# A change to a kernel

A Trainium2 kernel in raw Bass. Each change is traced through the code before it is run; then its result is given, and at the end why.

## The inputs

From the reference program:

~~~python
D_MODEL = 1024
BATCH = 1
SEQ = 128
DEPTH = 4
DEC_BATCH = 1
DEC_SEQ = 512
PAST_LEN = 128
GRID_W = 64
N_MIXERS = 3
N_HEADS = 16
N_KV_HEADS = 4
HEAD_DIM = D_MODEL // N_HEADS
Q_PER_KV = N_HEADS // N_KV_HEADS
QKV_DIM = (N_HEADS + 2 * N_KV_HEADS) * HEAD_DIM
WINDOW = 128
BLOCK = 128
ROPE_THETA = 10000.0
POOL_WINDOWS = (2, 4, 8, 16)
N_POOL_GROUPS = 4
POOL_GROUP_DIM = D_MODEL // N_POOL_GROUPS
N_FFT_GROUPS = 4
FFT_GROUP_DIM = D_MODEL // N_FFT_GROUPS
D_FF = ((8 * D_MODEL // 3 + 127) // 128) * 128
CONV_W = 3
EPS = 1e-6
NEG_INF = -1e30
N_ATTN_LAYERS = (DEPTH + 2) // 3
N_POOL_LAYERS = (DEPTH + 1) // 3
N_FFT_LAYERS = DEPTH // 3
kernel_name = 'hybrid_diffusion_prefix_trunk_step'
_drawn_inputs = setup_inputs
def setup_inputs(seed: int = 0) -> dict:
    key = jax.random.key(seed)
    ks = jax.random.split(key, 24)
    def nrm(k, shape, scale=1.0):
        return jax.random.normal(k, shape, jnp.float32) * scale
    cache_shape = (DEC_BATCH, N_ATTN_LAYERS, PAST_LEN, N_KV_HEADS, HEAD_DIM)
    return {
        'x_prompt': nrm(ks[0], (BATCH, SEQ, D_MODEL)),
        'x_sample': nrm(ks[1], (DEC_BATCH, DEC_SEQ, D_MODEL)),
        'cache_k': nrm(ks[2], cache_shape),
        'cache_v': nrm(ks[3], cache_shape),
        'c': nrm(ks[4], (DEC_BATCH, D_MODEL)),
        'c_ctx': nrm(ks[5], (D_MODEL,)),
        'norm_mix': 1.0 + nrm(ks[6], (DEPTH, D_MODEL), 0.1),
        'norm_ffn': 1.0 + nrm(ks[7], (DEPTH, D_MODEL), 0.1),
        'ada_w': nrm(ks[8], (DEPTH, D_MODEL, 6 * D_MODEL), 0.5 * D_MODEL ** -0.5),
        'ada_b': nrm(ks[9], (DEPTH, 6 * D_MODEL), 0.02),
        'attn_w_qkv': nrm(ks[10], (N_ATTN_LAYERS, D_MODEL, QKV_DIM), D_MODEL ** -0.5),
        'attn_q_norm': 1.0 + nrm(ks[11], (N_ATTN_LAYERS, HEAD_DIM), 0.1),
        'attn_k_norm': 1.0 + nrm(ks[12], (N_ATTN_LAYERS, HEAD_DIM), 0.1),
        'attn_sink': nrm(ks[13], (N_ATTN_LAYERS, N_HEADS)),
        'attn_w_o': nrm(ks[14], (N_ATTN_LAYERS, N_HEADS * HEAD_DIM, D_MODEL), (N_HEADS * HEAD_DIM) ** -0.5),
        'pool_w': nrm(ks[15], (N_POOL_LAYERS, N_POOL_GROUPS, POOL_GROUP_DIM, POOL_GROUP_DIM), POOL_GROUP_DIM ** -0.5),
        'pool_scale': 1.0 + nrm(ks[16], (N_POOL_LAYERS, D_MODEL), 0.1),
        'fnet_w': nrm(ks[17], (N_FFT_LAYERS, D_MODEL, D_MODEL), D_MODEL ** -0.5),
        'ffn_w_in': nrm(ks[18], (DEPTH, D_MODEL, 2 * D_FF), D_MODEL ** -0.5),
        'ffn_conv_w': nrm(ks[19], (DEPTH, CONV_W, 2 * D_FF), CONV_W ** -0.5),
        'ffn_conv_b': nrm(ks[20], (DEPTH, 2 * D_FF), 0.02),
        'ffn_w_out': nrm(ks[21], (DEPTH, D_FF, D_MODEL), D_FF ** -0.5),
    }
def setup_inputs(seed=0):
    import zlib
    import numpy as np
    out = dict(_drawn_inputs(seed))
    spreads = {}
    factors = {'cache_k': 3.174, 'attn_q_norm': 8.0, 'attn_sink': 8.0, 'ffn_conv_b': 5.079}
    for name, (base, spread) in spreads.items():
        noise = np.random.default_rng([zlib.crc32(name.encode()), seed]).standard_normal(out[name].shape)
        drawn = base * np.exp(spread * noise) if base else spread * noise
        out[name] = __import__('jax').numpy.asarray(drawn.astype(out[name].dtype))
    for name, factor in factors.items():
        out[name] = (out[name] * factor).astype(out[name].dtype)
    return out
~~~

## The kernel

This version passes the check below. Parts that the changes do not touch are left out, as marked.

~~~python
from contextlib import ExitStack
import numpy as np
import concourse.bass as bass
from concourse import mybir
F32 = mybir.dt.float32
F32R = mybir.dt.float32r
ALU = mybir.AluOpType
ACT = mybir.ActivationFunctionType
P = 128
D = 1024
KT = D // P
LAT, CTX = 512, 128
LAT0, CTX0 = 1, 514
NT = 644
NH = NT // 2
DEPTH = 4
KINDS = ("attn", "pool", "fnet", "attn")
HD = 64
# ... lines 19 to 21 left out
HALF = FT // 2
AW = 256
NCH = 6 * D // AW
CT = AW // P
# ... lines 26 to 29 left out
POOL_SPAN = [(max(P * b - REACH, 0), min(P * (b + 1) + REACH, LAT)) for b in range(LAT // P)]
POOL_AT = (0, P + REACH, P + REACH, 2 * P + 3 * REACH, 3 * P + 4 * REACH)
POOL_COLS = 4 * P + 4 * REACH
MIX_UNITS = {"attn": 20, "pool": 0, "fnet": 8}
FFN_UNITS = 2 * (2 * HALF + KT)
# ... lines 35 to 40 stand in the diff
RMS0 = [sum(2 + (10 if k == "attn" else 0) for k in KINDS[:i]) for i in range(DEPTH)]
STREAMS = ((LAT0, LAT, 0), (CTX0, CTX, 1))
class Chain:
    def __init__(self, eng, sem):
        self.eng, self.sem, self.n, self.off = eng, sem, 0, 0
# ... lines 46 to 54 left out
def build(nc, t):
    with ExitStack() as ctx:
        def sb(name, shape, dt=F32, stack=None):
            return (stack or ctx).enter_context(nc.sbuf_tensor(name, shape, dt))
        def sem(name):
            return ctx.enter_context(nc.semaphore(name))
        x = sb("x", [P, KT, NT])
        h_hi = sb("h_hi", [P, KT, NT], F32R)
        h_lo = sb("h_lo", [P, KT, NT], F32R)
        w_raw = [sb(f"w_raw{s}", [P, HALF, P]) for s in range(2)]
        w_hi = [sb(f"w_hi{s}", [P, HALF, P], F32R) for s in range(2)]
# ... lines 66 to 71 stand in the diff
        gains = sb("gains", [P, DEPTH, 2, KT, 2])
        gain_now = sb("gain_now", [P, KT, 2])
        pool_scale = sb("pool_scale", [P, KT, 2])
        pool_gate = sb("pool_gate", [P, KT, 2])
        conv = sb("conv", [P, DEPTH * 2 * FT, 4])
# ... lines 77 to 80 left out
        ones = sb("ones", [P, 1])
        two_heads = sb("two_heads", [P, 2])
        ident = sb("ident", [P, P])
# ... lines 84 to 89 stand in the diff
        with ExitStack() as a:
            sq = [sb(f"sq{s}", [P, NT], F32, a) for s in range(2)]
            sq_sum = sb("sq_sum", [P, NT], F32, a)
# ... lines 93 to 139 left out
        ps = ctx.enter_context(nc.psum_tensor("ps", [P, 8, 512], F32))
        INV_LAT, INV_CTX = 4, 5
        SUMS = slice(256, 266)
        ADA_APART = ps[:, 6, 0:AW], ps[:, 7, 0:CT * ROW_COLS]
# ... lines 144 to 169 left out
        hh_made = sem("hh_made")
        hl_made = sem("hl_made")
        cond_made = sem("cond_made")
# ... lines 173 to 179 stand in the diff
        conv_done = sem("conv_done")
        silu_made = sem("silu_made")
        prod_made = sem("prod_made")
# ... lines 183 to 222 left out
        def explicit(layer, second):
            return KINDS[layer] in ("pool", "fnet") and not second
        def halves(ap):
# ... lines 226 to 231 stand in the diff
        for layer, kind in enumerate(KINDS):
            if kind == "attn":
                a = layer // 3
                units += [(KT, t["w_qkv"], 12 * a + n) for n in range(12)]
                units += [(KT, t["w_o"], KT * a + n) for n in range(KT)]
            elif kind == "fnet":
                units += [(KT, t["w_fnet"], n) for n in range(KT)]
            for half in range(2):
                units += [(KT, t["w_in"], (2 * layer + half) * 2 * HALF + n) for n in range(2 * HALF)]
                units += [(HALF, t["w_out"], (2 * layer + half) * KT + n) for n in range(KT)]
        assert len(units) == UNIT0[DEPTH]
        COND_CONSTS = ((cond_act, "cond"), (pick, "pick"))
        CONSTS = ((ada_bias, "ada_bias"), (gains, "gains"), (pool_scale, "pool_scale"),
# ... lines 245 to 251 left out
        KEYS = ((128, 384), (0, 384), (0, 384), (0, 256), (128, 256))
        BLOCKS = ((1, 2, 3), (0, 1, 2, 3), (0, 1, 2, 3), (0, 1, 3), (1,))
        WORK = [(nb, tile) for nb in range(5) for tile in range(KT)]
        def chunk_of_work(layer, w):
            c = FIRST_CHUNKS + w // 2 - 1
            return c if layer == 0 and w % 2 == 0 and FIRST_CHUNKS <= c < NCH else None
        def out_bank(layer, w):
            return ps[:, 6 + (w % 2 if layer else 0), 0:P]
        block = ctx.enter_context(nc.Block())
        @block.sync
        def _(sp):
            def load_unit(u, par, k, src):
                if not isinstance(u, int) or u >= 2:
                    sp.wait_ge(lo_made, u - 1)
                sp.dma_start(w_raw[par][:, 0:k, :], src).then_inc(raw_in[par], 16)
            def load_units(u0, n):
                for u in range(u0, u0 + n):
                    k, arr, row = units[u]
# ... lines 270 to 277 stand in the diff
                return arr[bass.ds(row, 1)].rearrange("a p (k c) -> p (a k) c", k=k)
            def load_first(c):
                sp.dma_start(first_w[c - 2][:], chunk_rows(c)).then_inc(first_in[c - 2], 16)
            for dst, src in COND_CONSTS:
                sp.dma_start(dst[:], t[src]).then_inc(cond_in, 16)
            sp.dma_start(x[:], t["x"]).then_inc(x_in, 16)
            for c in range(2):
                load_chunk(c, c, chunk_rows(c))
            for c in range(2, 4):
                load_first(c)
            for dst, src in CONSTS:
                sp.dma_start(dst[:], t[src]).then_inc(const_in, 16)
            for c in range(4, 6):
                load_first(c)
# ... lines 292 to 298 stand in the diff
                    load_units(u0, 2)
                    sp.wait_ge(unit_done, u0)
                a = layer // 3
                if kind == "attn":
                    for dst, src in ((rope_cos[:], t["rope_cos"]), (rope_sin[:], t["rope_sin"]),
                                     (band[:], t["band"]), (ck[:], t["cache_k"][a]), (cv[:], t["cache_v"][a])):
                        sp.dma_start(dst, src).then_inc(stage_in, 16)
                elif kind == "fnet":
                    sp.dma_start(tab_raw[:, 0:6, :], t["dft"][4:10].rearrange("k p c -> p k c")).then_inc(tab_in[1], 16)
                    sp.dma_start(ctx_tab[:], t["dft_ctx"]).then_inc(ctx_tab_in, 16)
                for n in range(MIX_UNITS[kind]):
                    if n >= 2:
                        load_units(u0 + n, 1)
                    if layer == 0 and n in (2, 3):
                        load_chunk(FIRST_CHUNKS + n - 2, n % 2, chunk_rows(FIRST_CHUNKS + n - 2))
                    if kind == "attn" and n == 13:
                        sp.wait_ge(qk_ready, 10 * (a + 1))
                        sp.wait_ge(qkv_out, 12 * (a + 1))
                        sp.dma_start(t["new_k"][a], qkv[:, K0:K0 + 2, CTX0:CTX0 + CTX]).then_inc(out_sent, 16)
                        sp.dma_start(t["new_v"][a], qkv[:, V0:V0 + 2, CTX0:CTX0 + CTX]).then_inc(out_sent, 16)
                        if layer == 0:
                            for c in range(FIRST_CHUNKS + 2, NCH):
                                load_chunk(c, c % 2, chunk_rows(c))
                if layer + 1 < DEPTH and KINDS[layer + 1] == "pool":
                    sp.wait_ge(o_done, 40 * (a + 1))
                    sp.dma_start(pool_tab[:], t["pool_tab"]).then_inc(pool_in, 16)
                for half in range(2):
                    ub = u0 + MIX_UNITS[kind] + half * (2 * HALF + KT)
                    up_row = (2 * layer + half) * 2 * HALF
                    if half and layer + 1 < DEPTH and KINDS[layer + 1] == "fnet":
# ... lines 329 to 353 stand in the diff
                sp.dma_start(t["y"][:, o, :], x[:, o, :]).then_inc(out_sent, 16)
            sp.wait_ge(out_sent, 16 * (4 + KT))
        @block.gpsimd
        def _(pool):
# ... lines 358 to 368 left out
            for layer in range(DEPTH):
                for second in (False, True):
                    m = 2 * layer + second
                    for kk in range(1, KT):
# ... lines 373 to 375 left out
                        pool.tensor_tensor(sq_sum[:], sq_sum[:], sq[kk % 2][:], ALU.add).then_inc(sq_added, 1)
                    if KINDS[layer] == "attn" and not second:
# ... lines 378 to 381 left out
                        for w in range(w0, w0 + 40):
                            nb, tile = WORK[w - w0]
                            end = KEYS[nb][1] if nb == 4 else 512
# ... lines 385 to 392 left out
        def _(pe):
            def unit(u, par, k, rhs, ready=None, prior=None, middle=None):
                pe.wait_ge(lo_made, u + 1)
                if prior is None or not isinstance(prior, int) or prior > 0:
                    pe.wait_ge(taken[par], prior)
                for kk in range(k):
                    if middle and kk == k // 2:
                        middle()
                    if ready:
                        ready(kk)
                    b_hi, b_lo = rhs(kk)
                    for n, (w, b) in enumerate(((w_hi, b_hi), (w_hi, b_lo), (w_lo, b_hi))):
                        for hf in range(2):
                            mm = pe.matmul(ps[:, 2 * par + hf, 0:NH], w[par][:, kk, :],
                                           b[:, hf * NH:(hf + 1) * NH],
                                           start=(kk == 0 and n == 0), stop=(kk == k - 1 and n == 2))
                mm.then_inc(unit_done, 1)
            def h_tiles(kk):
# ... lines 411 to 413 left out
            def unit_pair(u, layer, second):
                def tile(s, kk):
# ... lines 416 to 420 left out
                    for n, (w, b) in enumerate(((w_hi, h_hi), (w_hi, h_lo), (w_lo, h_hi))):
                        for hf in range(2):
                            mm = pe.matmul(ps[:, 2 * s + hf, 0:NH], w[s][:, kk, :],
                                           b[:, kk, hf * NH:(hf + 1) * NH],
                                           start=(kk == 0 and n == 0), stop=(kk == KT - 1 and n == 2))
                    if kk == KT - 1:
                        mm.then_inc(unit_done, 1)
# ... lines 428 to 437 left out
            def block_sums(src, sel, cols):
                for tb in range(5):
                    at = TOKEN_BLOCKS[tb]
                    c0 = SUMS.start + 2 * tb
                    mm = pe.matmul(ps[:, INV_CTX, c0:c0 + cols], src[:, at:at + P], sel, start=True, stop=True)
                return mm
            def turn_back(r):
                pe.wait_ge(inv_made, r + 1)
                for tb in range(5):
                    out = ps[:, INV_LAT, tb * P:(tb + 1) * P] if tb < 4 else ps[:, INV_CTX, 0:P]
                    mm = pe.transpose(out, inv_wide[:, tb, :], ident[:])
                mm.then_inc(inv_turned, 1)
# ... lines 450 to 466 left out
            def chunk_turn(c):
                return c // 2 if c < 2 else c // 2 - (FIRST_CHUNKS - 2) // 2
            def ada_multiply(batch, b, par, turn, out=ADA_APART):
                if batch == 0 and b >= 2:
                    weights = first_w[b - 2]
                    pe.wait_ge(first_in[b - 2], 16)
                else:
                    weights = ada_w[par]
                    pe.wait_ge(ada_in[par], turn * 16 + 16)
                first = isinstance(b, int) and b == 0
                if first and batch:
                    pe.wait_ge(ada_row, batch)
                    pe.wait_ge(ada_done, batch)
                for r in range(2):
                    for j in range(4):
                        mm = pe.matmul(out[0][32 * j:32 * j + 32, :],
# ... lines 483 to 489 stand in the diff
                    mm = pe.matmul(out[1][:, n * ROW_COLS:(n + 1) * ROW_COLS], ada_rows[:, n * P:(n + 1) * P],
                                   pick[:], start=True, stop=True)
                mm.then_inc(ada_col, 1)
# ... lines 493 to 495 left out
            for c in range(FIRST_CHUNKS):
                ada_multiply(0, c, c % 2, chunk_turn(c))
            ada_turn(0)
            pe.wait_ge(const_in, 16 * len(CONSTS))
            for layer, kind in enumerate(KINDS):
# ... lines 501 to 504 left out
                if kind == "attn":
# ... lines 506 to 513 left out
                    for v in range(2):
                        if v or a:
                            pe.wait_ge(v_ready, 2 * a + v)
                        for tb in range(5):
                            at = TOKEN_BLOCKS[tb]
                            mm = pe.transpose(ps[:, 6 + tb // 4, (tb % 4) * P:(tb % 4 + 1) * P],
                                              qkv[:, V0 + v, at:at + P], ident[:])
                        mm.then_inc(v_turned, 1)
# ... lines 522 to 526 left out
                    def scores(w):
# ... lines 528 to 532 left out
                        for hd in range(2):
# ... lines 534 to 538 left out
                            mm = pe.matmul(out[:, lo:hi], q, qkv[rows, K0 + ga, first:first + hi - lo],
                                           start=True, stop=True)
                            if nb < 4:
                                mm = pe.matmul(out[:, 384:512], q, ck[rows, ga, :], start=True, stop=True)
                            mm.then_inc(s_done, 1)
                    def turn(w):
                        nb, _ = WORK[w - w0]
                        for hd in range(2):
# ... lines 547 to 551 left out
                            for b in BLOCKS[nb]:
                                mm = pe.transpose(ps[:, 4 + hd, b * P:(b + 1) * P],
                                                  prob[w % 3][:, hd, b * P:(b + 1) * P], ident[:])
                            mm.then_inc(t_done, 1)
                    def values(w):
# ... lines 557 to 561 left out
                        for b in BLOCKS[nb]:
                            for hd in range(2):
                                kv = slice(HD * (2 * ga + hd), HD * (2 * ga + hd + 1))
                                v = cv[:, kv] if b == 3 else v_tok[:, nb - 1 + b, kv]
                                mm = pe.matmul(out_bank(layer, w)[HD * hd:HD * hd + HD, :], v,
                                               probT[w % 2][hd][:, b * P:(b + 1) * P],
                                               start=(b == BLOCKS[nb][0]), stop=(b == BLOCKS[nb][-1]))
                        mm.then_inc(o_done, 1)
# ... lines 570 to 585 left out
                elif kind == "pool":
                    def group_product(n):
                        par, g = n % 2, n // 2
# ... lines 589 to 593 left out
                        for tb in range(5):
                            at = TOKEN_BLOCKS[tb]
                            for kk in range(2):
                                mm = pe.matmul(ps[:, 4 + 2 * par + tb // 4, (tb % 4) * P:(tb % 4 + 1) * P],
                                               h_whole[:, 2 * g + kk, at:at + P], ada_w[0][:, n, kk * P:(kk + 1) * P],
                                               start=(kk == 0), stop=(kk == 1))
                        mm.then_inc(z_done, 1)
                    def pooling(n):
                        par, g = n % 2, n // 2
# ... lines 603 to 608 left out
                        for tb in range(5):
                            t0, t1 = POOL_SPAN[tb] if tb < 4 else (0, CTX)
                            mm = pe.matmul(ps[:, 2 * par + tb // 4, t0:t1], z[par][:, tb * P:(tb + 1) * P],
                                           pool_tab[:, g, POOL_AT[tb]:POOL_AT[tb] + t1 - t0],
                                           start=(tb in (0, 4)), stop=(tb in (3, 4)), skip_group_check=True)
                        mm.then_inc(pool_done, 1)
# ... lines 615 to 619 left out
                else:
                    pe.wait_ge(tabl_made, 2)
                    for g in range(4):
                        for tb in range(5):
# ... lines 624 to 634 left out
                            for kk in range(2):
                                for n, (hx, tab) in enumerate(((h_hi, tab_hi), (h_hi, tab_lo), (h_lo, tab_hi))):
                                    mm = pe.matmul(ps[:, 4 + tb % 4, :], hx[:, 2 * g + kk, at:at + P],
                                                   tab[:, kk, :], start=(kk == 0 and n == 0),
                                                   stop=(kk == 1 and n == 2))
                            mm.then_inc(ft_mm, 1)
# ... lines 641 to 644 left out
                        for c in range(2):
                            if g:
                                pe.wait_ge(ftl_made, 6 * (g - 1) + 4 + c + 1)
                            for tb in range(4):
                                for part in range(2):
                                    col = part * 256 + c * P
                                    for n, (ab, tab) in enumerate(((ab_hi, tab_hi), (ab_hi, tab_lo),
                                                                   (ab_lo, tab_hi))):
                                        pe.matmul(ps[:, 2 * c, :], ab[:, tb, col:col + P],
# ... lines 654 to 656 left out
                            for part in range(2):
                                col = part * 256 + c * P
                                mm = pe.matmul(ps[:, 2 * c + 1, 0:CTX], ab_ctx[:, col:col + P],
                                               ctx_tab[:, part * P:part * P + P], start=(part == 0),
                                               stop=(part == 1))
                            mm.then_inc(ft_mm, 1)
# ... lines 663 to 699 stand in the diff
                            u = i * 2 + (ub + 2 * HALF + 2 + n)
                            unit(u, n, HALF, f_tiles, None, i + (ub + 2 * HALF + 2) // 2)
        @block.scalar
        def _(act):
            def split_hi(u, par, k, turn):
                if not isinstance(u, int) or u >= 2:
                    act.wait_ge(unit_done, u - 1)
                act.wait_ge(raw_in[par], turn * 16 + 16)
                act.activation(w_hi[par][:, 0:k, :], w_raw[par][:, 0:k, :], ACT.Copy).then_inc(hi_made, 1)
# ... lines 709 to 734 left out
            def root(i, done, used, scale, cols):
# ... lines 736 to 738 left out
                act.activation(rms[:, :, 0:cols],
                               ps[:, INV_CTX, SUMS].rearrange("p (b c) -> p b c", c=2)[:, :, 0:cols], ACT.Sqrt,
                               bias=eps[:, 0:1], scale=scale).then_inc(rms_made, 1)
            def gained(layer, second, tiles):
                m = 2 * layer + second
                shift = 24 if second else 0
                for kk in tiles:
# ... lines 746 to 748 left out
                    for at, n, cnd in STREAMS:
                        op = act.activation(h_hi[:, kk, at:at + n], x[:, kk, at:at + n], ACT.Identity,
                                            scale=gain_now[:, kk, cnd:cnd + 1])
# ... lines 752 to 772 left out
            act.activation(cond_act[:], cond_act[:], ACT.Silu).then_inc(cond_made, 1)
# ... lines 774 to 778 left out
            for layer, kind in enumerate(KINDS):
                u0 = UNIT0[layer]
                norm(layer, False, 1 if layer and not explicit(layer, False) else 0)
                if kind == "attn":
# ... lines 783 to 803 left out
                    def exps(w):
# ... lines 805 to 808 left out
                        for hd in range(2):
                            st = stat[:, w % 2, hd, :]
                            act.wait_ge(max_made, 2 * w + hd + 1)
                            act.activation(prob[w % 3][:, hd, lo:hi + 1], prob[w % 3][:, hd, lo:hi + 1], ACT.Exp,
                                           bias=st[:, 1:2], scale=HD ** -0.5,
                                           accum_out=st[:, 2:3]).then_inc(exp_made, 1)
# ... lines 815 to 848 left out
                if kind == "fnet":
# ... lines 850 to 852 left out
                    for g in range(4):
                        for tb in range(5):
                            act.wait_ge(ft_mm, 7 * g + tb + 1)
                            act.activation(ab_hi[:, tb, :] if tb < 4 else ab_ctx[:], ps[:, 4 + tb % 4, :],
                                           ACT.Copy).then_inc(fth_made, 1)
                        for c in range(2):
                            act.wait_ge(ft_mm, 7 * g + 5 + c + 1)
                            act.activation(h_hi[:, 2 * g + c, LAT0:LAT0 + LAT], ps[:, 2 * c, :], ACT.Copy)
                            act.activation(h_hi[:, 2 * g + c, CTX0:CTX0 + CTX], ps[:, 2 * c + 1, 0:CTX],
# ... lines 862 to 864 left out
                if kind != "pool":
                    for n in range(KT):
                        if n == KT - 1:
                            act.wait_ge(unit_done, u0 + MIX_UNITS[kind])
                            gained(layer, True, (0,))
# ... lines 870 to 875 stand in the diff
                    act.wait_ge(taken[par], half_u + 1)
                    act.wait_ge(conv_done, v + 1)
                    act.wait_ge(prod_made, pair + 1)
                    for at, n, cnd in STREAMS:
                        op = act.activation(u_pad[par][:, at + 1:at + 1 + n], scaled[par][:, at:at + n],
                                            ACT.Identity, bias=scaled[par][:, SH0 + cnd:SH0 + cnd + 1])
                    op.then_inc(u_padded, 1)
                    act.wait_ge(u_padded, v + 1)
                    act.wait_ge(cond_made, 1)
                    act.activation(conv_out[par][:], u_pad[par][:, 1:NT + 1], ACT.Identity,
                                   bias=conv[:, v, 3:4] if isint else conv[:, bass.ds(v, 1), 3],
                                   scale=conv[:, v, 1:2] if isint else conv[:, bass.ds(v, 1), 1]
                                   ).then_inc(conv_init, 1)
                    if par == 0:
                        act.wait_ge(conv_done, v + 3)
                        act.activation(gate_act[:], conv_out[0][:], ACT.Silu).then_inc(silu_made, 1)
                for half in range(2):
                    ub = u0 + MIX_UNITS[kind] + half * (2 * HALF + KT)
                    v0 = (2 * layer + half) * 2 * HALF
# ... lines 895 to 923 left out
                if layer + 1 < DEPTH and KINDS[layer + 1] == "fnet":
# ... lines 925 to 927 left out
        def _(dve):
            own = Chain(dve, dve_own)
            def split_lo(u, par, k):
                dve.wait_ge(hi_made, u + 1)
                dve.tensor_tensor(w_lo[par][:, 0:k, :], w_raw[par][:, 0:k, :], w_hi[par][:, 0:k, :].bitcast(F32),
                                  ALU.subtract).then_inc(lo_made, 1)
            def split_next(u):
# ... lines 935 to 944 stand in the diff
                tiles = slice(CT * c0, CT * (c0 + n_chunks))
                dve.tensor_tensor(mods[layer % 2][:, tiles, :].rearrange("p (b n) c -> p b n c", n=CT), cols,
                                  ada_bias[:, layer, tiles, :].rearrange("p (b n) c -> p b n c", n=CT),
                                  ALU.add).then_inc(ada_done, 1)
            def invert(r, cols):
# ... lines 950 to 954 left out
                dve.tensor_copy(inv_wide[:].rearrange("p b (c n) -> p b c n", c=cols),
                                inv_rms[:, :, 0:cols].unsqueeze(3).broadcast_to((P, 5, cols, P // cols))
                                ).then_inc(inv_made, 1)
# ... lines 958 to 964 stand in the diff
                dve.wait_ge(gain_made, m + 1)
                if KINDS[layer] == "pool" and not second:
                    own.link(dve.tensor_tensor(pool_gate[:], md[:, 16:16 + KT, :], pool_scale[:], ALU.mult))
            def gained_low(layer, second, tiles):
                m = 2 * layer + second
                shift = 24 if second else 0
                for kk in tiles:
                    dve.wait_ge(hh_made, KT * m + kk + 1)
                    if kk == 0:
                        dve.tensor_tensor(h_lo[:, :, SH0:NT], mods[layer % 2][:, shift:shift + KT, :],
                                          h_hi[:, :, SH0:NT].bitcast(F32), ALU.subtract)
                    for at, n, cnd in STREAMS:
# ... lines 977 to 981 left out
            def norm(layer, second, first=0):
# ... lines 983 to 993 left out
                dve.tensor_copy(rstd[:, CTX0:CTX0 + CTX], ps[:, INV_CTX, 0:CTX]).then_inc(rstd_made, 1)
# ... lines 995 to 1018 left out
            def rescale(u, par):
                dve.wait_ge(unit_done, u + 1)
                dve.tensor_tensor(halves(scaled[par][:]), product(par), halves(rstd[:]),
                                  ALU.mult).then_inc(taken[par], 1)
            def update(u, par, o, gate):
# ... lines 1024 to 1033 left out
                op.then_inc(taken[par], 1)
            dve.wait_ge(const_in, 16 * len(CONSTS))
            own.link(dve.tensor_scalar(neg_sink[:], sink[:], -1.0, None, ALU.mult))
            dve.tensor_scalar(sink_col[:], sink[:], HD ** 0.5, None, ALU.mult).then_inc(sink_scaled, 1)
# ... lines 1038 to 1041 left out
            for layer, kind in enumerate(KINDS):
# ... lines 1043 to 1057 left out
                if kind == "attn":
# ... lines 1059 to 1061 left out
                    def rotate(i):
# ... lines 1063 to 1076 left out
                        dve.tensor_tensor(lat, lat, swapped[:], ALU.add).then_inc(qk_ready, 1)
# ... lines 1078 to 1087 left out
                    for v in range(2):
# ... lines 1089 to 1091 left out
                        dve.tensor_copy(v_tok[:, 4, v * P:(v + 1) * P], ps[:, 7, 0:P]).then_inc(v_ready, 1)
                    rotate(9)
                    w0 = 40 * a
                    def masked(w):
# ... lines 1096 to 1101 left out
                        for hd in range(2):
                            dve.wait_ge(s_done, 2 * w + hd + 1)
                            st = stat[:, w % 2, hd, :]
                            own.link(dve.tensor_tensor_reduce(
                                out=prob[w % 3][:, hd, lo:hi], in0=ps[:, 2 * (w % 2) + hd, lo:hi],
                                in1=band[:, lo:hi], scale=1.0, scalar=-3e38, op0=ALU.add, op1=ALU.max,
                                accum_out=st[:, 0:1]))
                            head = 8 * ga + 4 * hd + r
                            dve.tensor_scalar(st[:, 1:2], st[:, 0:1], -(HD ** -0.5), neg_sink[:, a, head:head + 1],
                                              ALU.mult, ALU.min).then_inc(max_made, 1)
                    def normed(w):
# ... lines 1113 to 1118 left out
                        for hd in range(2):
                            dve.tensor_scalar(prob[w % 3][:, hd, lo:hi], prob[w % 3][:, hd, lo:hi],
                                              st[:, hd, 5:6], None, ALU.mult).then_inc(p_ready, 1)
# ... lines 1122 to 1138 left out
                    if layer == 0:
                        dve.wait_ge(ada_done, 2)
# ... lines 1141 to 1147 left out
                else:
# ... lines 1149 to 1170 left out
                    else:
                        for g in range(4):
                            if g < 2:
                                normed_tiles(layer, (2 * g + 4, 2 * g + 5))
                            for n in (2 * g, 2 * g + 1):
                                dve.wait_ge(pool_done, n + 1)
                                for at, m, cnd in STREAMS:
                                    op = dve.scalar_tensor_tensor(x[:, n, at:at + m], ps[:, 2 * (n % 2) + cnd, 0:m],
                                                                  gate[:, n, cnd:cnd + 1], x[:, n, at:at + m],
                                                                  ALU.mult, ALU.add)
                                op.then_inc(pool_taken, 1)
                norm(layer, True, 0 if kind == "pool" else 1)
                gate = mods[layer % 2][:, 40:40 + KT, :]
# ... lines 1184 to 1190 stand in the diff
                    split_lo(u + 2, par, k_next)
                    dve.wait_ge(conv_init, v + 1)
                    own.link(dve.scalar_tensor_tensor(conv_out[par][:], u_pad[par][:, 0:NT], cw(0),
                                                      conv_out[par][:], ALU.mult, ALU.add))
                    dve.scalar_tensor_tensor(conv_out[par][:], u_pad[par][:, 2:NT + 2], cw(2), conv_out[par][:],
                                             ALU.mult, ALU.add).then_inc(conv_done, 1)
                    if par == 1:
                        dve.wait_ge(silu_made, pair + 1)
                        dve.wait_ge(conv_done, v + 3)
                        dve.wait_ge(fl_made, pair + 1)
                        dve.tensor_tensor(prod[:], gate_act[:], conv_out[1][:], ALU.mult).then_inc(prod_made, 1)
                        dve.wait_ge(prod_made, pair + 2)
                        if isint:
                            fh, fl = f_hi[:, tile, :], f_lo[:, tile, :]
                        else:
# ... lines 1206 to 1235 stand in the diff
                            gain(layer + 1, False)
# ... lines 1237 to 1242 stand in the diff
    p = np.arange(P)
    tok = np.arange(LAT)
    d = p % HD
# ... lines 1246 to 1254 left out
    for g, w in enumerate(WINDOWS):
        for n, blocks in ((LAT, (0, 1, 3)), (CTX, (4,))):
            src, dst = np.arange(n)[:, None], np.arange(n)[None]
            first, end = np.clip(dst - w // 2, 0, n), np.clip(dst + w - w // 2, 0, n)
            mean = np.where((src >= first) & (src < end), (1.0 / (end - first)).astype(f), f(0)) - (src == dst)
            for b in blocks:
                t0, t1 = POOL_SPAN[b] if b < 4 else (0, CTX)
# ... lines 1262 to 1282 left out
def lay_out(i):
# ... lines 1284 to 1300 left out
    cond[:, :, ROW_COLS - 2] = i["c"][0].reshape(KT, P).T
    cond[:, :, ROW_COLS - 1] = i["c_ctx"].reshape(KT, P).T
    heads = [8 * (tl // 4) + 4 * hd + tl % 4 for tl in range(KT) for hd in range(2)]
    qcols = np.concatenate([np.arange(HD * h, HD * h + HD) for h in heads])
    cols = np.concatenate([np.arange(D + 256, D + 512), np.arange(D, D + 256), qcols])
    pairs = [n for j in range(FT) for n in (j, FT + j)]
    w_in = unit_rows(i["ffn_w_in"], KT).reshape(DEPTH, 2 * FT, P, KT * P)[:, pairs].reshape(-1, P, KT * P)
    conv = np.concatenate([i["ffn_conv_w"], i["ffn_conv_b"][:, None]], 1)
    conv = column(conv)[:, :, :, pairs].transpose(0, 1, 3, 2).reshape(P, DEPTH * 2 * FT, 4)
    head_gain = np.stack([np.tile(i["attn_q_norm"], (1, 2)), np.tile(i["attn_k_norm"], (1, 2))], -1)
    ck = i["cache_k"][0].reshape(2, P, 2, P).transpose(0, 3, 2, 1)
# ... lines 1312 to 1318 stand in the diff
        "w_qkv": unit_rows(i["attn_w_qkv"][:, :, cols], KT),
        "w_o": unit_rows(i["attn_w_o"][:, qcols], KT),
        "w_pool": unit_rows(i["pool_w"][0], 2).transpose(1, 0, 2).reshape(P, KT, 2 * P),
        "w_fnet": unit_rows(i["fnet_w"], KT),
        "w_in": w_in,
        "w_out": unit_rows(i["ffn_w_out"].reshape(DEPTH, 2, HALF * P, D), HALF),
        "conv": conv,
        "head_gain": head_gain.transpose(1, 0, 2),
        "sink": np.broadcast_to(i["attn_sink"], (P, 2, NHEADS)),
        "cache_k": ck,
        "cache_v": i["cache_v"][0].reshape(2, P, 256),
# ... lines 1330 to 1347 left out
~~~

## The check

Each version is built for the chip and then run in the instruction-level simulator with its race detector on. The run must end, and the outputs must be finite and agree with the reference within bounds. A version can fail by a data race, a semaphore race, a deadlock, NaN or inf, wrong values, a read of memory that it has not written, or a refusal by the build. The simulator fills memory that was never written with NaN and refuses most reads of bytes that still belong to an earlier tile.

## Change 1, to the kernel above

~~~diff
--- before.py
+++ after.py
@@ -35,6 +35,7 @@
 FIRST_CHUNKS = 2 * D // AW
 COND_COLS = 62
 ROW_COLS = 32
+TURNS0 = (NCH - FIRST_CHUNKS + 2) // 2
 SH0 = NT - 2
 UNIT0 = [sum(MIX_UNITS[k] + FFN_UNITS for k in KINDS[:i]) for i in range(DEPTH + 1)]
 SQ0 = [sum(2 * KT + (10 if k == "attn" else 0) for k in KINDS[:i]) for i in range(DEPTH)]
@@ -66,6 +67,7 @@
         w_lo = [sb(f"w_lo{s}", [P, HALF, P], F32R) for s in range(2)]
         ada_w = [sb(f"ada_w{s}", [P, KT, AW]) for s in range(2)]
         ada_rows = sb("ada_rows", [P, AW])
+        cond_wide = sb("cond_wide", [P, 2, D])
         cond_act = sb("cond_act", [P, KT, COND_COLS])
         mods = [sb(f"mods{s}", [P, 48, 2]) for s in range(2)]
         ada_bias = sb("ada_bias", [P, DEPTH, 48, 2])
@@ -84,6 +86,7 @@
         pick = sb("pick", [P, ROW_COLS])
         eps = sb("eps", [P, 1])
         u_pad = [sb(f"u_pad{s}", [P, NT + 2]) for s in range(2)]
+        dots = sb("dots", [P, 2, 2])
         rstd = sb("rstd", [P, NT])
         rms = sb("rms", [P, 5, 2])
         inv_rms = sb("inv_rms", [P, 5, 2])
@@ -173,7 +176,9 @@
         ada_in = [sem(f"ada_in{s}") for s in range(2)]
         first_in = [sem(f"first_in{c}") for c in range(2, FIRST_CHUNKS)]
         cond_in = sem("cond_in")
-        ada_mm = sem("ada_mm")
+        wide_in = sem("wide_in")
+        wide_made = sem("wide_made")
+        ada_used = sem("ada_used")
         ada_row = sem("ada_row")
         ada_col = sem("ada_col")
         ada_done = sem("ada_done")
@@ -226,6 +231,8 @@
             return ap.rearrange("p (a b) -> p a b", a=2)
         def z_product(s):
             return ps[:].rearrange("p b n -> p (b n)")[:, (4 + 2 * s) * 512:(4 + 2 * s) * 512 + 5 * P]
+        def row_tile(s):
+            return ada_w[s][:].rearrange("p k c -> p (k c)")[:, 0:D]
         def product(s):
             return ps[:, 2 * s:2 * s + 2, 0:NH]
         units = []
@@ -270,8 +277,13 @@
                     load_unit(u, u % 2, k, arr[row].rearrange("p (k c) -> p k c", k=k))
             def load_chunk(c, par, src):
                 if not isinstance(c, int) or c >= 2:
-                    sp.wait_ge(ada_mm, c - 1)
+                    sp.wait_ge(ada_used, c - 1)
                 sp.dma_start(ada_w[par][:], src).then_inc(ada_in[par], 16)
+            def load_tile(n, par):
+                sp.wait_ge(ada_used, n + (NCH - 1))
+                row = t["ada_t"][n] if isinstance(n, int) else \
+                    t["ada_t"][bass.ds(n, 1)].rearrange("a p k -> p (a k)")
+                sp.dma_start(row_tile(par), row).then_inc(ada_in[par], 16)
             def chunk_rows(c):
                 return t["ada_w"][c].rearrange("p (k c) -> p k c", k=KT)
             def looped(arr, k, row):
@@ -292,7 +304,8 @@
             load_units(0, 2)
             for c in range(6, FIRST_CHUNKS):
                 load_first(c)
-            sp.wait_ge(ada_mm, FIRST_CHUNKS)
+            sp.dma_start(cond_wide[:], t["cond_wide"]).then_inc(wide_in, 16)
+            sp.wait_ge(ada_used, FIRST_CHUNKS)
             for layer, kind in enumerate(KINDS):
                 u0 = UNIT0[layer]
                 if layer and kind != "pool":
@@ -329,25 +342,30 @@
                         sp.wait_ge(pool_done, KT)
                         sp.dma_start(tab_raw[:, 6:10, :],
                                      t["dft"][0:4].rearrange("k p c -> p k c")).then_inc(tab_in[0], 16)
-                    c0 = NCH * (layer + 1) + half * NCH // 2
+                    t0 = 48 * layer + 24 * half
+                    more = layer + 1 < DEPTH
                     with sp.Fori(0, HALF // 2) as i:
                         for n in range(4):
                             load_unit(i * 4 + (ub + n), n % 2, KT, looped(t["w_in"], KT, i * 4 + (up_row + n)))
-                            if n % 2 and layer + 1 < DEPTH:
+                            if n % 2 and more:
                                 if kind == "pool":
                                     sp.wait_ge(pool_done, KT)
-                                c = i * 2 + (c0 + n // 2)
-                                load_chunk(c, n // 2, looped(t["ada_w"], KT, c))
+                                load_tile(i * 2 + (t0 + n // 2), n // 2)
                     load_units(ub + 2 * HALF - 2, 2)
-                    if layer + 1 < DEPTH:
-                        for c in range(c0 + HALF - 1, c0 + HALF + 1):
-                            load_chunk(c, c % 2, chunk_rows(c))
-                    with sp.Fori(0, KT // 2) as i:
-                        for n in range(2):
-                            load_unit(i * 2 + (ub + 2 * HALF + n), n, HALF,
-                                      looped(t["w_out"], HALF, i * 2 + ((2 * layer + half) * KT + n)))
+                    for n in range(4):
+                        load_units(ub + 2 * HALF + n, 1)
+                        if more and n < 2:
+                            load_tile(t0 + 10 + n, n)
+                    for n in range(4, KT):
+                        load_units(ub + 2 * HALF + n, 1)
+                        if more:
+                            for m in range(2):
+                                load_tile(t0 + 2 * (n - 4) + 12 + m, m)
+                    if more:
+                        for m in range(4):
+                            load_tile(t0 + 20 + m, m % 2)
                     if half and layer + 1 < DEPTH and KINDS[layer + 1] == "pool":
-                        sp.wait_ge(ada_mm, NCH * (layer + 2))
+                        sp.wait_ge(ada_used, NCH + 48 * (layer + 1))
                         sp.dma_start(ada_w[0][:], t["w_pool"]).then_inc(w_pool_in, 16)
             for o in range(KT):
                 wait_taken(sp, UNIT0[DEPTH] - KT + o)
@@ -483,7 +501,7 @@
                                        cond_act[:, 4 * r + j, bass.ds(b * 2, ROW_COLS)],
                                        weights[:, 4 * r + j, :], start=(first and r == 0), stop=(r == 1),
                                        skip_group_check=True)
-                mm.then_inc(ada_mm, 1)
+                mm.then_inc(ada_used, 1)
             def ada_turn(batch, out=ADA_APART):
                 pe.wait_ge(ada_row, batch + 1)
                 for n in range(CT):
@@ -663,37 +681,21 @@
                     pe.wait_ge(ftl_made, 24)
                     for n in range(KT):
                         unit(u0 + n, n % 2, KT, h_tiles, None, (u0 + n) // 2)
-                last = layer + 1 == DEPTH
                 for half in range(2):
                     ub = u0 + MIX_UNITS[kind] + half * (2 * HALF + KT)
-                    c0 = NCH * (layer + 1) + half * NCH // 2
                     fl0 = (2 * layer + half) * HALF
                     if half == 0:
                         unit_pair(ub, layer, True)
                     else:
                         unit(ub, 0, KT, h_tiles, None, ub // 2)
                         unit(ub + 1, 1, KT, h_tiles, None, ub // 2)
-                    batch = 2 + 2 * layer + half
-                    if not last:
-                        ada_multiply(batch, 0, 0, chunk_turn(c0))
-                    if last:
-                        with pe.Fori(0, HALF // 2) as i:
-                            for n in range(4):
-                                u = ub + 2 + n
-                                unit(i * 4 + u, n % 2, KT, h_tiles, None, i * 2 + u // 2)
-                    else:
-                        for n in range(2, 2 * HALF):
-                            unit(ub + n, n % 2, KT, h_tiles, None, (ub + n) // 2)
-                            if n % 2 and n < 2 * HALF - 1:
-                                b = n // 2
-                                ada_multiply(batch, b, b % 2, chunk_turn(c0 + b))
-                        ada_multiply(batch, HALF - 1, (HALF - 1) % 2, chunk_turn(c0 + HALF - 1))
-                        ada_multiply(batch, HALF, HALF % 2, chunk_turn(c0 + HALF))
+                    with pe.Fori(0, HALF // 2) as i:
+                        for n in range(4):
+                            u = ub + 2 + n
+                            unit(i * 4 + u, n % 2, KT, h_tiles, None, i * 2 + u // 2)
                     def gated(kk):
                         pe.wait_ge(fl_made, fl0 + kk + 2)
                     unit(ub + 2 * HALF, 0, HALF, f_tiles, gated, (ub + 2 * HALF) // 2)
-                    if not last:
-                        ada_turn(batch)
                     unit(ub + 2 * HALF + 1, 1, HALF, f_tiles, None, (ub + 2 * HALF) // 2)
                     with pe.Fori(0, KT // 2 - 1) as i:
                         for n in range(2):
@@ -870,6 +872,9 @@
                         split_next(u0 + MIX_UNITS[kind] - KT + n)
                         square_tile(layer, True, n)
                     norm(layer, True, 1)
+                if layer == 0:
+                    act.wait_ge(wide_in, 16)
+                    act.activation(cond_wide[:], cond_wide[:], ACT.Silu).then_inc(wide_made, 1)
                 def up_step(u, par, half_u, pair, v, k_next):
                     isint = isinstance(v, int)
                     split_hi(u + 2, par, k_next, half_u + 1)
@@ -935,10 +940,25 @@
                 if u + 2 < len(units):
                     split_lo(u + 2, u % 2, units[u + 2][0])
             def ada_copy(batch, end, out=ADA_APART):
-                dve.wait_ge(ada_mm, end)
+                dve.wait_ge(ada_used, end)
                 if batch:
                     dve.wait_ge(ada_col, batch)
                 dve.tensor_copy(ada_rows[:], out[0]).then_inc(ada_row, 1)
+            def ada_dot(turn, par):
+                dve.wait_ge(ada_in[par], turn * 16 + 16 * (TURNS0 + 1))
+                dve.wait_ge(ada_used, turn * 2 + (NCH + par))
+                if par == 0:
+                    dve.wait_ge(ada_done, turn + 2)
+                for cnd in range(2):
+                    op = dve.tensor_tensor_reduce(
+                        out=ps[:, 6 - 2 * cnd:8 - 2 * cnd, :].rearrange("p b n -> p (b n)"), in0=row_tile(par), in1=cond_wide[:, cnd, :],
+                        scale=1.0, scalar=0.0, op0=ALU.mult, op1=ALU.add, accum_out=dots[:, par, cnd:cnd + 1])
+                op.then_inc(ada_used, 1)
+            def ada_put(turn, tile, layer):
+                dve.wait_ge(ada_used, turn * 2 + (NCH + 2))
+                tiles = slice(tile, tile + 2) if isinstance(tile, int) else bass.ds(tile, 2)
+                dve.tensor_tensor(mods[layer % 2][:, tiles, :], dots[:], ada_bias[:, layer, tiles, :],
+                                  ALU.add).then_inc(ada_done, 1)
             def ada_add(batch, layer, c0, n_chunks, out=ADA_APART):
                 dve.wait_ge(ada_col, batch + 1)
                 cols = out[1].rearrange("p (n b c) -> p b n c", n=CT, c=2)[:, 0:n_chunks, :, :]
@@ -958,7 +978,7 @@
             def gain(layer, second):
                 m = 2 * layer + second
                 md = mods[layer % 2]
-                dve.wait_ge(ada_done, m + 1 if layer == 0 else 2 * layer + 1 + second)
+                dve.wait_ge(ada_done, m + 1 if layer == 0 else 12 * (2 * layer - 1 + second) + 2)
                 sc = 32 if second else 8
                 dve.scalar_tensor_tensor(gain_now[:], md[:, sc:sc + KT, :], 1.0,
                                          gains[:, layer, int(second), :, :], ALU.add, ALU.mult).then_inc(gain_made, 1)
@@ -1184,7 +1204,7 @@
                 last = layer + 1 == DEPTH
                 if kind == "attn":
                     dve.wait_ge(out_sent, 32 * (layer // 3 + 1))
-                def up_step(u, par, v, pair, tile, k_next, batch=None):
+                def up_step(u, par, v, pair, tile, k_next, dot=None):
                     isint = isinstance(v, int)
                     cw = (lambda n: conv[:, v, n:n + 1]) if isint else (lambda n: conv[:, bass.ds(v, 1), n])
                     rescale(u, par)
@@ -1206,30 +1226,41 @@
                             fh, fl = (ff[:, bass.ds(tile, 1), :].rearrange("p a n -> p (a n)") for ff in (f_hi, f_lo))
                         own.link(dve.tensor_scalar(fh, prod[:], 1.0, None, ALU.mult))
                         dve.tensor_tensor(fl, prod[:], fh.bitcast(F32), ALU.subtract).then_inc(fl_made, 1)
-                        if batch is not None:
-                            ada_copy(batch, (batch + 1) * (NCH // 2))
+                    elif dot is not None:
+                        turn, slot, tile = dot
+                        ada_dot(turn, slot)
+                        if slot:
+                            ada_put(turn, tile, layer + 1)
                 for half in range(2):
                     ub = u0 + MIX_UNITS[kind] + half * (2 * HALF + KT)
                     v0 = (2 * layer + half) * 2 * HALF
-                    batch = 2 + 2 * layer + half
+                    t0 = 48 * layer + 24 * half
+                    more = not last
                     with dve.Fori(0, HALF // 2) as i:
                         own.enter(i, 6)
                         for n in range(4):
                             up_step(i * 4 + (ub + n), n % 2, i * 4 + (v0 + n), i * 2 + (v0 + n) // 2,
-                                    i * 2 + n // 2, KT)
+                                    i * 2 + n // 2, KT,
+                                    (i + t0 // 2, n // 2, i * 2 + 24 * half) if more else None)
                     own.leave(HALF // 2)
                     for n in range(2 * HALF - 2, 2 * HALF):
-                        up_step(ub + n, n % 2, v0 + n, (v0 + n) // 2, n // 2, HALF, None if last else batch)
+                        up_step(ub + n, n % 2, v0 + n, (v0 + n) // 2, n // 2, HALF)
                     ud = ub + 2 * HALF
+                    def ada_pair(turn, tile):
+                        for m in range(2):
+                            ada_dot(turn, m)
+                        ada_put(turn, tile, layer + 1)
                     for n in range(2):
                         update(ud + n, n, n, gate)
                         split_next(ud + n)
-                        if n == 0 and not last:
-                            ada_add(batch, layer + 1, half * NCH // 2, NCH // 2)
+                        if more:
+                            ada_pair(t0 // 2 + 5 + n, 24 * half + 10 + 2 * n)
                     with dve.Fori(0, KT // 2 - 2) as i:
                         for n in range(2):
                             update(i * 2 + (ud + 2 + n), n, i * 2 + (2 + n), gate)
                             split_lo(i * 2 + (ud + 4 + n), n, HALF)
+                            if more:
+                                ada_pair(i * 2 + (t0 // 2 + 7 + n), i * 4 + (24 * half + 14 + 2 * n))
                     early = half and not last and not explicit(layer + 1, False)
                     for n in range(KT - 2, KT):
                         if early and n == KT - 1:
@@ -1237,6 +1268,8 @@
                         update(ud + n, n % 2, n, gate)
                         if early and n == KT - 1:
                             gained_low(layer + 1, False, (0,))
+                        if more and n == KT - 2:
+                            ada_pair(t0 // 2 + 11, 24 * half + 22)
                         split_next(ud + n)
 def shape_constants():
     f = np.float32
@@ -1312,7 +1345,9 @@
     out = {
         "x": token_columns(i["x_sample"][0], i["x_prompt"][0]),
         "cond": cond,
-        "ada_w": i["ada_w"].reshape(DEPTH, KT, P, NCH, AW).transpose(0, 3, 2, 1, 4).reshape(-1, P, KT * AW),
+        "cond_wide": np.broadcast_to(np.stack([i["c"][0], i["c_ctx"]]), (P, 2, D)),
+        "ada_t": i["ada_w"][1:].transpose(0, 2, 1).reshape(-1, P, D),
+        "ada_w": i["ada_w"][0].reshape(KT, P, NCH, AW).transpose(2, 1, 0, 3).reshape(NCH, P, KT * AW),
         "ada_bias": twice(column(i["ada_b"])),
         "gains": twice(np.stack([column(i["norm_mix"]), column(i["norm_ffn"])], 2)),
         "pool_scale": twice(column(i["pool_scale"])[:, 0]),
~~~

### Trace

1. The diff, hunk by hunk.
- `TURNS0` is a new constant.
- SBUF gains `cond_wide` [P,2,1024] and `dots` [P,2,2].
- Semaphore `ada_mm` becomes `ada_used`; `wide_in` and `wide_made` are new.
- `row_tile(s)` is the first 1024 columns of `ada_w[s]`.
- SP: `load_chunk` waits on `ada_used`; `load_tile` is new; `cond_wide` is loaded; FFN loads tiles between weight units, with the w_out loop unrolled.
- SP: the wait before the w_pool DMA becomes `NCH + 48 * (layer + 1)`.
- PE: FFN loses `ada_multiply` and `ada_turn`; every layer takes the Fori form.
- ACT: Silu on `cond_wide` in layer 0.
- DVE: `ada_dot` (PSUM banks 4-7, `dots`) and `ada_put` (`mods`, `ada_done`); new `gain` threshold; calls in `up_step` and the update loops.
- Host: `cond_wide` and `ada_t` are new; `ada_w` keeps layer 0 only.

2. Constants. D_FF = 2816, so FT = 22 and HALF = 11; NCH = 24, FIRST_CHUNKS = 8, TURNS0 = 9. In layer 0 each `ada_in[par]` gets one early chunk plus eight of chunks 8..23, nine increments. `turn * 16 + 16 * (TURNS0 + 1)` is 160 at turn 0, the tenth DMA. This agrees.

3. `ada_used`. PE raises it to 24 in layer 0. `ada_dot` at turn 0, par 0 waits for `0 + 24`, so DVE's first increment follows all of PE's, and dot k makes the count 25+k. Could mixed incrementers meet a wait early? `load_tile(0)` waits for 23 (chunk 22, the last user of buffer 0), `load_tile(1)` for 24 (chunk 23), `load_tile(2)` for 25 (dot 0). Each count has one possible producer, and each buffer has one DMA in flight. No semaphore race.

4. Turns per half. The Fori has 5 trips: slot 0 at n=0, slot 1 and the put at n=2, giving turns 0..4 and tiles 0,2,..8. The two updates give turns 5, 6 (tiles 10, 12). The two-trip loop gives 7..10 (tiles 14, 16, 18, 20). n == KT-2 gives 11 (tile 22). That is 12 turns and 24 tiles. The base `t0 // 2` is 24*layer + 12*half. SP loads 10 tiles in its loop, two with the first two w_out units, eight with units 4..7, then four: 24. Parity is n%2 throughout.

5. `ada_done`. Layer 0 leaves 2; turn t makes t+3. `gain` for layer 1 waits for 14, then 26; for layer 2, 38. Thus the first gain needs tiles 0..23 and the second all 48. Shift, scale and gate at 0..23 belong to the first half, 24..47 to the second, as `sc = 32 if second else 8` requires. The next dot into `dots[:, 0]` waits for `turn + 2`, the previous put. For par 1, `ada_used >= turn*2 + 25` comes after that wait.

6. Deadlock in the up loop? Middle trip i=2: SP loads units ub+8, ub+9, then tile t0+4, which needs dot t0+2 (DVE step 4, trip 1). Unit ub+9 itself needs `split_lo` of ub+7, DVE step 5, so the tile wait is no later. DVE step 8 splits ub+10, loaded after tile t0+4, then runs the slot 0 dot. Step 10 splits ub+12, loaded after tile t0+5. Every tile precedes its dot without a circle.

7. Deadlock in w_out? Units ud..ud+3 need only up-step splits. Tiles 10, 11 need dots 8, 9. Unit ud+4 needs the split of ud+2 at update 0; turn 5 then uses tiles 10, 11. Tiles 12, 13 need turn 5; turn 6 follows the split of ud+3, whose unit is already in. The pattern holds to unit ud+7, which needs the split of ud+5, and tiles 18, 19, which need turn 8. Turn 9 follows the split of ud+6, loaded. Tiles 20, 21 need turn 9; turn 10 follows the split of ud+7, loaded. Turn 11 consumes 22, 23 before `split_next(ud + 6)` asks for a unit that SP loads after tile 23. No cycle.

8. The pool boundary. SP waits for `ada_used` 24+48 = 72, reached by the last dot of layer 0 in turn 11, again before the split that needs layer 1's units. Only then does w_pool overwrite `ada_w[0]`. Layer 1's first tile waits for `pool_done` KT, after the group products that read w_pool.

9. Is `cond_wide` written before DVE reads it? `act.activation(cond_wide...).then_inc(wide_made, 1)` increments a semaphore that no printed line waits on. The first dot is in up step 0, after `dve.wait_ge(conv_init, v + 1)`. ACT issues that conv activation after the Silu, and waits in between for its own `u_padded`. The Trainium skill's PSUM page calls ScalarE's queue strict FIFO; that alone speaks of issue order. The code itself signals two-part ACT writes by the last part only (`op.then_inc(u_padded, 1)` after two streams), so a later ACT increment does cover earlier ACT work. The unwaited semaphore is redundant rather than a hole, and later layers are further on. The DMA into `cond_wide` is covered by `act.wait_ge(wide_in, 16)`.

10. PSUM. cnd 0 writes banks 6-7, cnd 1 banks 4-5; PE's FFN units use `2 * par + hf`, banks 0-3. Banks 4 and 5 hold the inverse norm, but DVE copies it to `rstd` before any rescale, hence before any dot. Can the next norm's `block_sums` hit bank 5 during turn 11? It reads `sq_sum` of all eight tiles, and tile 7 is updated on DVE after turn 11, whose put waited for its dots. Next-layer transposes or products into banks 4-7 need `inv_wide`, h or qkv, which rest on DVE work later still. Old attention, pool and fnet readers feed x updates that precede FFN. Ordered.

11. Legality. The outputs are fp32, 1024 columns over two adjacent banks; the one-bank limit in the Trainium skill's PSUM page is for a matmul, and VectorE may write 4-byte dtypes. Both SBUF inputs start at partition 0, so there is no quadrant mismatch. Successive dots into the same scratch are separated by the `ada_used` wait. `ada_put` shapes are all [P,2,2], dynamic slices included. `own.enter(i, 6)`: four conv links plus two for par 1 is still six.

12. Values. `ada_t` row n is layer 1 + n//48, tile n%48, partition = output column within it, free = input index in natural order. `cond_wide` holds c then c_ctx in the same order, Silu applied once. The sum starts at `scalar=0.0`, in fp32, bias added in the put. `mods[(layer+1)%2]` was last read in layer-1. The result matches the former product.

13. Space. `cond_wide` adds 8192 bytes per partition and `dots` 16. The stacked allocations in lines 93 to 139 are left out, so the total cannot be formed. This remains an open risk.

14. Weighing. Waits, counts and layouts close. The riskiest new access is DVE's read of `cond_wide`, closed by `dve.wait_ge(conv_init, v + 1)` behind the Silu on ACT. The remaining doubts are SBUF space and the builder's view of the two-bank scratch write. The forecast is a pass.

Verdict before the run: it passes the check (chance of passing: 77 in 100).

### Result

The version passed the check. It also gave the right result on a Trainium2 chip.

## Why change 1 passed

A near version deadlocked:

~~~text
DeadlockException: Deadlock detected!
simulate(): machine quiescent with 9 timeline(s) still parked — deadlock:
  Core 0: ACT waits for SP, SP waits for PE, PE waits for PL, PL waits for ACT.
  The program has branches, so an instruction said to be still to come may never run.
  Core 0: ACT is stuck at I-13160 (Activation, kernel.py:710): raw_in1 (Sem104) is 640 and must be >= 656. SP I-429 (DMACopy, kernel.py:273) would add 16, but comes 5 instructions after I-21304, where SP is stuck; 55 more instructions would add to it.
[cut]
~~~

From that version to this one:

~~~diff
--- before.py
+++ after.py
@@ -348,5 +348,5 @@
                         for n in range(4):
                             load_unit(i * 4 + (ub + n), n % 2, KT, looped(t["w_in"], KT, i * 4 + (up_row + n)))
-                            if n % 2 == 0 and more:
+                            if n % 2 and more:
                                 if kind == "pool":
                                     sp.wait_ge(pool_done, KT)
~~~

The fragile place is the start of layer 1, the pool layer. `if layer and kind != "pool"` denies it the early `load_units(u0, 2)`, so its first two units, 80 and 81 (`UNIT0[1]` = 20 + 60), are loaded inside the FFN loop. That loop also holds `sp.wait_ge(pool_done, KT)`. `if n % 2 and more` puts this wait after units 80 and 81.

The near version's `n % 2 == 0` puts it between them. The message fits: `raw_in1` 640 is 40 odd units of layer 0, and the missing 656 is unit 81. ACT, in `split_hi` of 81 (turn 40 of parity 1 asks for 656; the lines that call it at the end of layer 0 are left out), cannot go on to layer 1's norm. The cycle then reads: PL waits for ACT, PE for PL, and SP for PE. The SP wait is `pool_done`: PE raises it, while the loop's other waits are on `lo_made`, which DVE makes, and `ada_used`, which by then counts DVE's dots. The load that would feed ACT stands after the wait where SP is stuck.

The rule comes from the code and the message: a queue must issue the loads an engine needs before it waits on a result that follows that engine's work, even one that another engine signals. The passing order keeps `pool_done` behind both units. The chip also ran this version correctly; no chip run of the near version is shown.

The trace in hindsight. The forecast was right. Steps 6 to 8 carried the deadlock question, and their counts recompute. Yet step 6 traced only `lo_made` and dot waits, and step 8 took `pool_done` only as protection for the weights in `ada_w[0]`. Neither asked whether units 80 and 81 are in before SP waits, the one ordering the near run shows to be decisive.

Step 9 infers completion cover from `u_padded`; step 10 rests partly on left-out norm lines; step 13 could not form the space total. The pass settles the build's space and the two-bank scratch write, and the chip's right result agrees.

To carry over. When a load queue gains or moves a wait between weight loads, check the first trip in each kind of layer: every unit that earlier work on another engine still needs must be issued before a wait on a result that follows that work.
